# A change to a kernel

A Trainium2 kernel in Tile. Each change is traced through the code before it is run; then its result is given, and at the end why.

## The inputs

From the reference program:

~~~python
D_MODEL = 2048
BATCH = 1
SEQ = 512
DEPTH = 2
MIX_WIDTH = 2048
CONV_WIDTH = 1024
CONV_KERNEL = 31
MOBA_HEADS = 8
MOBA_HEAD_DIM = 128
MOBA_WIDTH = MOBA_HEADS * MOBA_HEAD_DIM
MOBA_BLOCK = 256
MOBA_TOPK = 3
MOBA_QCHUNK = 32
EVEN_IN = 3 * CONV_WIDTH + 4 * MOBA_WIDTH
DSA_HEADS = 16
DSA_HEAD_DIM = 128
DSA_WIDTH = DSA_HEADS * DSA_HEAD_DIM
Q_LORA = 512
KV_LORA = 256
IDX_HEADS = 16
IDX_DIM = 64
DSA_TOPK_MAX = 256
DSA_QCHUNK = 128
ODD_IN = Q_LORA + KV_LORA + IDX_DIM + IDX_HEADS + DSA_WIDTH
N_EVEN = (DEPTH + 1) // 2
N_ODD = DEPTH // 2
EPS = 1e-6
kernel_name = 'hybrid_conformer_moba_dsa_block'
_drawn_inputs = setup_inputs
def setup_inputs(seed: int = 0) -> dict:
    key = jax.random.key(seed)
    ks = jax.random.split(key, 24)
    f32 = jnp.float32
    out_mult = (2.0 * DEPTH) ** -0.5
    def w(k, shape, fan_in, mult=1.0):
        return jax.random.normal(k, shape, f32) * (mult * fan_in ** -0.5)
    def gain(k, shape):
        return 1.0 + 0.02 * jax.random.normal(k, shape, f32)
    def bias(k, shape):
        return 0.02 * jax.random.normal(k, shape, f32)
    return {
        'x': jax.random.normal(ks[0], (BATCH, SEQ, D_MODEL), f32),
        'even_norm': gain(ks[1], (N_EVEN, D_MODEL)),
        'even_w_in': w(ks[2], (N_EVEN, D_MODEL, EVEN_IN), D_MODEL),
        'even_b_glu': bias(ks[3], (N_EVEN, 2 * CONV_WIDTH)),
        'even_w_dw': w(ks[4], (N_EVEN, CONV_KERNEL, CONV_WIDTH), CONV_KERNEL),
        'even_b_dw': bias(ks[5], (N_EVEN, CONV_WIDTH)),
        'even_conv_ln_g': gain(ks[6], (N_EVEN, CONV_WIDTH)),
        'even_conv_ln_b': bias(ks[7], (N_EVEN, CONV_WIDTH)),
        'even_w_pw': w(ks[8], (N_EVEN, CONV_WIDTH, CONV_WIDTH), CONV_WIDTH),
        'even_b_pw': bias(ks[9], (N_EVEN, CONV_WIDTH)),
        'even_w_out': w(ks[10], (N_EVEN, MIX_WIDTH, D_MODEL), MIX_WIDTH, out_mult),
        'odd_norm': gain(ks[11], (N_ODD, D_MODEL)),
        'odd_w_in': w(ks[12], (N_ODD, D_MODEL, ODD_IN), D_MODEL),
        'odd_q_norm': gain(ks[13], (N_ODD, Q_LORA)),
        'odd_w_qb': w(ks[14], (N_ODD, Q_LORA, DSA_WIDTH), Q_LORA),
        'odd_kv_norm': gain(ks[15], (N_ODD, KV_LORA)),
        'odd_w_uk': w(ks[16], (N_ODD, DSA_HEADS, DSA_HEAD_DIM, KV_LORA), DSA_HEAD_DIM),
        'odd_w_uv': w(ks[17], (N_ODD, DSA_HEADS, KV_LORA, DSA_HEAD_DIM), KV_LORA),
        'odd_w_iq': w(ks[18], (N_ODD, Q_LORA, IDX_HEADS * IDX_DIM), Q_LORA),
        'odd_ik_ln_g': gain(ks[19], (N_ODD, IDX_DIM)),
        'odd_ik_ln_b': bias(ks[20], (N_ODD, IDX_DIM)),
        'odd_w_out': w(ks[21], (N_ODD, DSA_WIDTH, D_MODEL), DSA_WIDTH, out_mult),
        'final_norm': gain(ks[22], (D_MODEL,)),
    }
def setup_inputs(seed=0):
    import zlib
    import numpy as np
    out = dict(_drawn_inputs(seed))
    spreads = {}
    factors = {'even_norm': 8.0,
     'even_b_glu': 8.0,
     'even_b_dw': 8.0,
     'even_conv_ln_g': 8.0,
     'even_conv_ln_b': 8.0,
     'even_b_pw': 8.0,
     'odd_norm': 6.607,
     'odd_q_norm': 8.0,
     'odd_kv_norm': 8.0,
     'odd_ik_ln_g': 8.0,
     'odd_ik_ln_b': 8.0,
     'final_norm': 2.824}
    for name, (base, spread) in spreads.items():
        noise = np.random.default_rng([zlib.crc32(name.encode()), seed]).standard_normal(out[name].shape)
        drawn = base * np.exp(spread * noise) if base else spread * noise
        out[name] = jnp.asarray(drawn.astype(out[name].dtype))
    for name, factor in factors.items():
        out[name] = (out[name] * factor).astype(out[name].dtype)
    return out
~~~

## The kernel

This version passes the check below. Parts that the changes do not touch are left out, as marked.

~~~python
from contextlib import ExitStack
import concourse.bass as bass
import concourse.tile as tile
from concourse import mybir
F32 = mybir.dt.float32
F32R = mybir.dt.float32r
I32 = mybir.dt.int32
AF = mybir.ActivationFunctionType
OP = mybir.AluOpType
PSUM = bass.MemoryType.PSUM
DRAM = bass.MemoryType.DRAM
P = 128
T = 512
NT = T // P
DM = 2048
KC = DM // P
CW = 1024
NCW = CW // P
TAPS = 31
HE = 8
HO = 16
# ... lines 22 to 30 stand in the diff
BIG = 3.0e38
OUT = -3.4e38
CUT = -3.3e38
def f32(ap):
    return ap.bitcast(F32)
class Builder:
    def __init__(self, tc, ctx, d, out):
        self.tc = tc
        self.nc = tc.nc
        self.d = d
        self.out = out
        self.t = 30.0
        p = lambda name, **k: ctx.enter_context(tc.tile_pool(name=name, bufs=1, **k))
        self.sb = p("sb")
        self.ps = p("ps", space=PSUM)
        self.dr = p("dr", space=DRAM)
        self.n = 0
        self.marks = []
    def at(self, t):
        self.tc.cur_priority = int(1000 * max(t, 1.0))
# ... lines 51 to 57 stand in the diff
    def psum(self, tag):
        return self.ps.tile([P, 512], F32, tag="ps" + tag, name=self.name("ps" + tag), bufs=self.PB[tag])
    def const(self, name, shape, dt=F32):
        return self.sb.tile(list(shape), dt, tag="k_" + name, name=name, bufs=1)
    def mm3(self, ps, lh, ll, rh, rl, start, stop, first=False):
        mm = self.nc.tensor.matmul
        if first:
            mm(ps, lh, rh, start=start, stop=False)
            mm(ps, lh, rl, start=False, stop=False)
            return mm(ps, ll, rh, start=False, stop=stop)
        i = mm(ps, lh, rl, start=start, stop=False)
        mm(ps, ll, rh, start=False, stop=False)
        mm(ps, lh, rh, start=False, stop=stop)
        return i
    def split(self, src, th, tl, scale=None):
        nc = self.nc
        if scale is None:
            i = nc.scalar.activation(th, src, AF.Copy)
            nc.vector.tensor_tensor(tl, src, f32(th), op=OP.subtract)
        else:
# ... lines 78 to 120 stand in the diff
                for i, (wh, wl) in enumerate(w):
                    ws = slice((k - k0) * P, (k - k0 + 1) * P)
                    self.mm3(ps[i], wh[:, ws], wl[:, ws], xh, xl, k == 0, k == KC - 1, first=k < 4)
        self.t = t0 + 22
        return ps
    def colsum(self, src, rows=P, m=P):
        ps = self.psum("o")
        self.nc.tensor.matmul(ps[:m, :], self.ones[:rows, :m], src, start=True, stop=True)
        return ps[:m, :]
    def inv_rms(self, dst, sq, n, rows=P, t=None, cs=range(NT), gap=1.0):
        nc = self.nc
        at = (lambda o: None) if t is None else (lambda o: self.at(t + gap * o))
        at(0)
        sq = sq if isinstance(sq, list) else [sq]
        m = len(cs)
        ps = self.psum("o")
        for i, c in enumerate(cs):
            for j, a in enumerate(sq):
# ... lines 139 to 162 stand in the diff
        for c in range(NT):
            w = P * (c + 1)
            self.at(ts(c))
            ps = self.psum("s")
            cs = slice(c * P, (c + 1) * P)
            self.mm3(ps[:, :w], q[0][:, cs], q[1][:, cs], k[0][:, :w], k[1][:, :w], True, True)
            p = self.s(ptag)
            mn, sm = self.s("col", (P, 1)), self.s("col", (P, 1))
            nc.vector.tensor_tensor_reduce(out=p[:, :w], in0=ps[:, :w], in1=bias(c), scale=1.0, scalar=-OUT,
                                           op0=OP.add, op1=OP.min, accum_out=mn)
            nc.scalar.activation(p[:, :w], p[:, :w], AF.Exp, bias=mn, scale=-1.0, accum_out=sm)
            nc.vector.reciprocal(sm, sm)
            nc.vector.tensor_scalar(p[:, :w], p[:, :w], sm, None, op0=OP.mult)
            self.at(tt(c))
            if c == 0:
                px = [self.psum("x") for _ in range(3)]
            for j in range(c + 1):
                b, o = BLOCK[j]
                o += (c - j) * P
                nc.tensor.transpose(px[b][:, o:o + P], p[:, j * P:(j + 1) * P], self.ident)
        parts = []
        for b in (0, 1):
            ph, pl = self.s("pt", dt=F32R), self.s("pt", dt=F32R)
            self.split(px[b], ph, pl)
            parts.append((ph, pl))
        hl = self.s("pt", dt=F32R)
        self.split(px[2][:, :256], hl[:, :256], hl[:, 256:])
        parts.append((hl[:, :256], hl[:, 256:]))
        self.at(tv)
        po = self.psum("o")
        for j in range(NT):
            b, o = BLOCK[j]
            vh, vl = v(j)
            n = T - j * P
            self.mm3(po[:, j * P:], vh, vl, parts[b][0][:, o:o + n], parts[b][1][:, o:o + n], j == 0, j == NT - 1)
        return po
    def setup(self):
# ... lines 200 to 205 left out
        ps = self.psum("o")
# ... lines 207 to 210 left out
        self.ident = self.const("ident", (P, P))
        nc.vector.tensor_scalar(self.ident, jp, 0.0, None, op0=OP.is_equal)
# ... lines 213 to 220 left out
        self.at(0.5)
        nc.scalar.dma_start(self.xg, d["xg"])
        self.at(30)
        nc.sync.dma_start(self.cst, d["cst"])
        self.r = self.const("r", (P, T))
    def c(self, key, i=0, rows=P):
        o = COLS[key] + i
        return self.cst[:rows, o:o + 1]
    def load_x(self):
        nc, d = self.nc, self.d
        self.xs = []
        raw = []
# ... lines 233 to 242 stand in the diff
        with self.tc.issue_after(last):
            for k in range(KC):
                self.at(38 + 0.6 * k)
                sq = acc if k == 0 else self.s("tmp")
                nc.scalar.activation(sq, raw[k], AF.Square)
                if k:
                    nc.vector.tensor_tensor(acc, acc, sq, op=OP.add)
        self.inv_rms(self.r, acc, DM, t=54)
        self.at(self.t)
    def conv_in(self):
# ... lines 253 to 255 left out
        for n in range(NCW):
            if n == 0:
                pg, pv = self.gemm_pair(d["w_in"][NCW], d["w_in"][0])
                self.at(self.t)
            else:
                pg = self.gemm(d["w_in"][NCW + n], self.xs, tag="x" if n == 1 else "g")
            sg = self.s("tmp")
            nc.vector.tensor_tensor(sg, pg, self.r, op=OP.mult)
            nc.scalar.activation(sg, sg, AF.Sigmoid, bias=self.c("b_glu", NCW + n))
            if n:
                pv = self.gemm(d["w_in"][n], self.xs)
            va = self.s("tmp")
            nc.vector.tensor_tensor(va, pv, self.r, op=OP.mult)
            u = self.s("u", (P, TAPS - 1 + T))
# ... lines 270 to 280 stand in the diff
                    nc.vector.tensor_scalar(y, u[:, :T], self.c("w_dw", n * TAPS), self.c("b_dw", n),
                                            op0=OP.mult, op1=OP.add)
                else:
                    nc.vector.scalar_tensor_tensor(y, u[:, i:i + T], self.c("w_dw", n * TAPS + i), y,
                                                   op0=OP.mult, op1=OP.add)
            self.cy.append(y)
    def conv_norm(self, t):
        nc = self.nc
        def step():
            nonlocal t
            t += 1.8
            self.at(t)
        acc = self.s("row")
# ... lines 294 to 299 left out
        nc.scalar.activation(mu, self.colsum(acc), AF.Copy, scale=1.0 / CW)
# ... lines 301 to 304 left out
        acc = self.s("row")
        for n in range(NCW):
            step()
            sq = self.s("u") if n else acc
            nc.scalar.activation(sq, self.cy[n], AF.Square)
            if n:
                nc.vector.tensor_tensor(acc, acc, sq, op=OP.add)
        rs = self.s("row")
        t = self.inv_rms(rs, acc, CW, t=t + 4)
        for n in range(NCW):
            step()
            nc.vector.tensor_tensor(self.cy[n], self.cy[n], rs, op=OP.mult)
        t += 3
        for n in range(NCW):
            self.at(t + 0.1 * n)
            nc.scalar.activation(self.cy[n], self.cy[n], AF.Silu, scale=self.c("ln_g", n), bias=self.c("ln_b", n))
# ... lines 321 to 327 stand in the diff
            for w in range(3):
                ps = self.gemm(d["w_in"][(3 + w) * NCW + h], self.xs)
                z = self.s("tmp")
                if w == 0:
                    nc.vector.scalar_tensor_tensor(z, ps, -SCALE, self.r, op0=OP.mult, op1=OP.mult)
                else:
                    nc.vector.tensor_tensor(z, ps, self.r, op=OP.mult)
                if w == 2:
                    self.at(self.t + 2.5)
                    px = self.psum("x")
                    for j in range(NT):
                        nc.tensor.transpose(px[:, j * P:(j + 1) * P], z[:, j * P:(j + 1) * P], self.ident)
                    z = px
                zh, zl = self.s("T", dt=F32R), self.s("T", dt=F32R)
                self.split(z, zh, zl)
                parts.append((zh, zl))
            q, k, v = parts
            po = self.attention(q, k, lambda j: (v[0][:, j * P:(j + 1) * P], v[1][:, j * P:(j + 1) * P]),
                                lambda c: self.cmask[:, T - P * (c + 1):],
                                lambda c: th + 23 + 1.3 * c, lambda c: th + 32 + 1.3 * c, th + 42)
            ps = self.gemm(d["w_in"][6 * NCW + h], self.xs)
# ... lines 349 to 399 stand in the diff
        for i, z in enumerate(zs):
            if i == 0:
                nc.scalar.activation(acc, z, AF.Square)
            else:
                sq = self.s("u")
                nc.scalar.activation(sq, z, AF.Square)
                nc.vector.tensor_tensor(acc, acc, sq, op=OP.add)
        rs = self.s("row")
        self.inv_rms(rs, acc, n)
        parts = []
        for i, z in enumerate(zs):
            nc.vector.scalar_tensor_tensor(z, z, self.c(key, i), rs, op0=OP.mult, op1=OP.mult)
            zh, zl = self.s(tag, dt=F32R), self.s(tag, dt=F32R)
            self.split(z, zh, zl)
            parts.append((zh, zl))
        return parts
    def scaled(self, n, tag):
        ps = self.gemm(self.d["w_in2"][n], self.xs)
        z = self.s(tag)
        self.nc.vector.tensor_tensor(z, ps, self.r, op=OP.mult)
# ... lines 420 to 437 stand in the diff
        nc.scalar.activation(sq[:DI, :], ik[:DI, :], AF.Square)
        rs = self.s("row")
        self.inv_rms(rs, sq, DI, DI)
        nc.vector.scalar_tensor_tensor(ik[:DI, :], ik[:DI, :], self.c("ik_g", 0, DI), rs[:DI, :],
                                       op0=OP.mult, op1=OP.mult)
        nc.vector.tensor_scalar(ik[:DI, :], ik[:DI, :], self.c("ik_b", 0, DI), None, op0=OP.add)
        nc.sync.dma_start(ik[DI:, :], ik[:DI, :])
        lo, hi = slice(0, DI), slice(DI, P)
        ilh, ihl = self.s("T", dt=F32R), self.s("T", dt=F32R)
        nc.scalar.activation(ihl[lo, :], ik[lo, :], AF.Copy)
        nc.scalar.activation(ilh[hi, :], ik[hi, :], AF.Copy)
        nc.vector.tensor_tensor(ilh[lo, :], ik[lo, :], f32(ihl[lo, :]), op=OP.subtract)
        nc.vector.tensor_tensor(ihl[hi, :], ik[hi, :], f32(ilh[hi, :]), op=OP.subtract)
        h0, zh = self.s("T", dt=F32R), self.s("T", dt=F32R)
        nc.vector.memset(f32(h0[hi, :]), 0.0)
        nc.vector.memset(f32(zh[lo, :]), 0.0)
        nc.scalar.activation(h0[lo, :], ik[lo, :], AF.Copy)
        nc.scalar.activation(zh[hi, :], ik[hi, :], AF.Copy)
        gates = []
# ... lines 457 to 475 stand in the diff
                cross, main = (ilh, h0) if e == 0 else (ihl, zh)
                for c in range(1, NT):
                    w = P * (c + 1)
                    cs = slice(c * P - KTOP, (c + 1) * P - KTOP)
                    px = self.psum("s")
                    nc.tensor.matmul(px[:, :w], iq[:, cs], cross[:, :w], start=True, stop=False)
                    nc.tensor.matmul(px[:, :w], iq[:, cs], main[:, :w], start=False, stop=True)
                    rl = self.s("tmp")
                    nc.scalar.activation(rl[:, :w], px[:, :w], AF.Relu)
                    if h == 0:
                        nc.vector.tensor_scalar(sc[c][:, :w], rl[:, :w], iw[:, c, h:h + 1], None, op0=OP.mult)
# ... lines 487 to 497 left out
        for r in range(KTOP // 8):
            self.at(tk)
            tk += TKP
            m8 = [self.s("m8", (P, 8)) for _ in range(1, NT)]
            for c in range(1, NT):
                nc.vector.max(m8[c - 1], sc[c][:, :P * (c + 1)])
            for c in range(1, NT):
                a = sc[c][:, :P * (c + 1)]
                nc.vector.match_replace(out=a, in_to_replace=m8[c - 1], in_values=a, imm_value=OUT)
        for c in range(1, NT):
            a = sc[c][:, :P * (c + 1)]
            nc.vector.tensor_scalar(a, a, CUT, BIG, op0=OP.is_gt, op1=OP.mult)
        while len(gates) < HO:
            gate()
        def bias(c):
            return self.cmask[:, T - P:] if c == 0 else sc[c][:, :P * (c + 1)]
        self.ys = []
# ... lines 515 to 522 stand in the diff
                ps = self.psum("g")
                for a in range(2):
                    c = 2 * b + a
                    for k in range(2):
# ... lines 527 to 547 stand in the diff
                    else:
                        self.split(ps, zh, zl)
                    parts.append((zh, zl))
                k, q = parts
# ... lines 552 to 617 stand in the diff
def _columns():
# ... lines 619 to 625 stand in the diff
NCOLS = _columns()
def body(tc, d, out):
    with ExitStack() as ctx:
        b = Builder(tc, ctx, d, out)
        b.setup()
        b.load_x()
        b.even()
        b.odd()
        b.final()
    return b
def layout(inputs):
    import numpy as np
    I = {k: np.asarray(v) for k, v in inputs.items()}
    cont = np.ascontiguousarray
    def tiles(w):
# ... lines 641 to 651 stand in the diff
    a["w_iq"] = tiles(I["odd_w_iq"][0])
    qb = tiles(I["odd_w_qb"][0]).reshape(HO // 2, 2, P, 512).transpose(0, 2, 1, 3).reshape(HO // 2, P, 1024)
# ... lines 654 to 660 stand in the diff
    a["cst"] = cont(np.concatenate([
# ... lines 662 to 668 stand in the diff
    import numpy as np
# ... lines 670 to 681 stand in the diff
~~~

## The check

Each version is built for the chip and then run in the instruction-level simulator with its race detector on. The run must end, and the outputs must be finite and agree with the reference within bounds. A version can fail by a data race, a semaphore race, a deadlock, NaN or inf, wrong values, a read of memory that it has not written, or a refusal by the build. The simulator fills memory that was never written with NaN and refuses most reads of bytes that still belong to an earlier tile. Tile gives a tile its slot at its first write; tiles of one tag take their slots in the order in which the code first writes them, while other ready work may be reordered; a deadlock over slots is found when the kernel is built.

## Change 1, to the kernel above

~~~diff
--- before.py
+++ after.py
@@ -22,9 +22,10 @@
 HI = 16
 DI = 64
 KTOP = 128
+H = T // 2
 TKP = 4.0
 GI = 4
-PIECE = 512
+PIECE = 1024
 EPS = 1e-6
 SCALE = 128.0 ** -0.5
 IWS = 1.0 / 32.0
@@ -51,7 +52,7 @@
     def name(self, s):
         self.n += 1
         return f"{s}_{self.n}"
-    BUFS = dict(A1=16, A2=16, G=8, Y=16, T=8, C=8, tmp=4, p=2, wr=4, wh=3, wl=3, u=2, pt=8, row=2, col=24, m8=6)
+    BUFS = dict(Z=56, T=8, sc=3, tmp=4, p=2, W=11, u=2, pt=8, row=2, col=24, m8=6)
     def s(self, tag, shape=(P, T), dt=F32):
         return self.sb.tile(list(shape), dt, tag=tag, name=self.name(tag), bufs=self.BUFS[tag])
     PB = dict(g=2, s=2, x=3, o=1)
@@ -78,43 +79,145 @@
             i = nc.scalar.activation(th, src, AF.Copy, scale=scale)
             nc.vector.scalar_tensor_tensor(tl, src, scale, f32(th), op0=OP.mult, op1=OP.subtract)
         return getattr(i, "ins", i)
-    LEAD = 8.0
-    def weights(self, dram, t, tags=("wr", "wh", "wl"), queue=None):
-        n = dram.shape[-1]
+    LEAD = 10.0
+    def raw(self, dram, t):
         self.at(t - self.LEAD)
-        raw = self.s(tags[0], (P, PIECE))
-        wh = self.s(tags[1], (P, PIECE), F32R)
-        wl = self.s(tags[2], (P, PIECE), F32R)
-        (queue or self.nc.sync).dma_start(raw[:, :n], dram)
-        self.split(raw[:, :n], wh[:, :n], wl[:, :n])
+        w = self.s("W", (P, PIECE))[:, :dram.shape[-1]]
+        self.nc.sync.dma_start(w, dram)
+        return w
+    def parts(self, raw):
+        n = raw.shape[-1]
+        wh, wl = [self.s("W", (P, PIECE), F32R)[:, :n] for _ in range(2)]
+        self.split(raw, wh, wl)
         return wh, wl
-    STEP = 0.65
+    def weights(self, dram, t):
+        return self.parts(self.raw(dram, t))
+    STEP = 0.68
+    def gemms(self, drams, xs, tags, m=P, n=T, order=None):
+        nk = len(xs)
+        ps = [self.psum(tag) for tag in tags]
+        per = PIECE // P
+        t = self.t
+        for k0 in range(0, nk, per):
+            k1 = min(k0 + per, nk)
+            ks = [k for k in (order or range(nk)) if k0 <= k < k1]
+            for dram, p in zip(drams, ps):
+                wh, wl = self.weights(dram[:, k0 * m:k1 * m], t)
+                for k in ks:
+                    self.at(t)
+                    ws = slice((k - k0) * m, (k - k0 + 1) * m)
+                    xh, xl = xs[k]
+                    self.mm3(p[:m, :n], wh[:, ws], wl[:, ws], xh, xl, k0 == 0 and k == ks[0], k1 == nk and k == ks[-1])
+                    t += self.STEP
+        self.t = t
+        self.at(t)
+        return ps
     def gemm(self, dram, xs, m=P, tag="g", n=T):
-        nk = len(xs)
-        ps = self.psum(tag)
-        t0 = self.t
-        per = PIECE // P
-        cuts = list(range(0, nk, per)) + [nk]
-        for k0, k1 in zip(cuts, cuts[1:]):
-            nkk = k1 - k0
-            wh, wl = self.weights(dram[:, k0 * m:(k0 + nkk) * m], t0 + self.STEP * k0)
-            for k in range(nkk):
-                self.at(t0 + self.STEP * (k0 + k))
-                xh, xl = xs[k0 + k]
-                i = self.mm3(ps[:m, :n], wh[:, k * m:(k + 1) * m], wl[:, k * m:(k + 1) * m], xh, xl,
-                         k0 + k == 0, k0 + k == nk - 1)
-                if k0 + k == 0:
-                    self.marks.append((i.ins.name, t0))
-        self.t = t0 + self.STEP * nk
-        self.at(self.t)
-        return ps
+        return self.gemms([dram], xs, [tag], m, n)[0]
+    def op(self, src):
+        z = self.s("Z", dt=F32R)
+        self.split(src, z[:, :H], z[:, H:])
+        return z
+    def operands(self, b11, b12, b21, b22, plain=True):
+        nc = self.nc
+        ta, tb = self.s("p"), self.s("p")
+        t1, t2, t3, t4 = ta[:, :H], ta[:, H:], tb[:, :H], tb[:, H:]
+        nc.vector.tensor_tensor(t3, b22, b12, op=OP.subtract)
+        nc.vector.tensor_tensor(t1, b11, b12, op=OP.subtract)
+        nc.vector.scalar_tensor_tensor(t2, t1, -1.0, b22, op0=OP.mult, op1=OP.subtract)
+        nc.vector.scalar_tensor_tensor(t4, t2, -1.0, b21, op0=OP.mult, op1=OP.subtract)
+        o = dict(t3=self.op(t3))
+        if plain:
+            o["b11"] = self.op(b11)
+            o["b21"] = self.op(b21)
+        for key, src in (("t4", t4), ("t1", t1), ("t2", t2), ("b22", b22)):
+            o[key] = self.op(src)
+        return o
+    def unit(self, dw, ys, xt, tags):
+        nc = self.nc
+        td, tb = tags
+        t = self.t
+        Q = PIECE // T
+        KH = len(ys)
+        def piece(i, j, q):
+            return self.raw(dw[i][j][:, q * PIECE:(q + 1) * PIECE], t)
+        def product(ps, key, w, q):
+            nonlocal t
+            wh, wl = w
+            for kk in range(Q):
+                k = Q * q + kk
+                y = ys[k][key]
+                for m in range(2):
+                    self.at(t)
+                    ms = slice(m * P, (m + 1) * P)
+                    ml = slice(H + m * P, H + (m + 1) * P)
+                    ws = slice(kk * T, (kk + 1) * T)
+                    self.mm3(ps[m], y[:, ms], y[:, ml], wh[:, ws], wl[:, ws], k == 0 and key != "t2", k == KH - 1)
+                    t += self.STEP
+        def add(i, j, ps, op=OP.add):
+            for m in range(2):
+                x = xt[i][2 * j + m]
+                nc.vector.tensor_tensor(x, x, ps[m], op=op)
+        two = lambda tag: [self.psum(tag), self.psum(tag)]
+        D, A = two(td), two("g")
+        for q in range(KH // Q):
+            a11, a21 = piece(0, 0, q), piece(1, 0, q)
+            w1 = self.parts(a11)
+            nc.vector.tensor_tensor(a21, a21, a11, op=OP.add)
+            w3 = self.parts(a21)
+            product(A, "b11", w1, q)
+            product(D, "t3", w3, q)
+        self.at(t)
+        add(1, 1, D, OP.subtract)
+        add(0, 0, A)
+        B = two(tb)
+        for q in range(KH // Q):
+            product(B, "b21", self.parts(piece(0, 1, q)), q)
+        self.at(t)
+        add(0, 0, B)
+        D = two(td)
+        for q in range(KH // Q):
+            product(D, "t4", self.parts(piece(1, 1, q)), q)
+        self.at(t)
+        add(1, 0, D, OP.subtract)
+        E, F = two(tb), two(td)
+        for q in range(KH // Q):
+            a21, a22, a11, a12 = piece(1, 0, q), piece(1, 1, q), piece(0, 0, q), piece(0, 1, q)
+            nc.vector.tensor_tensor(a21, a21, a22, op=OP.add)
+            w1 = self.parts(a21)
+            nc.vector.tensor_tensor(a11, a11, a21, op=OP.add)
+            w2 = self.parts(a11)
+            nc.vector.tensor_tensor(a12, a12, a11, op=OP.add)
+            w4 = self.parts(a12)
+            product(E, "t1", w1, q)
+            product(A, "t2", w2, q)
+            product(F, "b22", w4, q)
+        self.t = t
+        self.at(t)
+        for m in range(2):
+            s = self.s("tmp")
+            nc.scalar.activation(s, E[m], AF.Copy)
+            nc.vector.tensor_tensor(s, s, A[m], op=OP.add)
+            for x, ps, op in ((xt[1][m], A[m], OP.subtract), (xt[1][2 + m], s, OP.subtract), (xt[0][2 + m], s, OP.add)):
+                nc.vector.tensor_tensor(x, x, ps, op=op)
+        for m in range(2):
+            x = xt[0][2 + m]
+            nc.vector.tensor_tensor(x, x, F[m], op=OP.add)
     def gemm_pair(self, da, db):
+        nc = self.nc
         ps = [self.psum("g"), self.psum("s")]
         t0 = self.t
         cuts = (0, 1, 4, 8, 12, 16)
         for k0, k1 in zip(cuts, cuts[1:]):
-            w = [self.weights(dram[:, k0 * P:k1 * P], t0 + 1.3 * k0 if k0 else 9.5, ("C", "T", "pt"),
-                              None if k0 else self.nc.scalar) for dram in (da, db)]
+            w = []
+            n = (k1 - k0) * P
+            for dram in (da, db):
+                self.at(t0 + 1.3 * k0 - 8 if k0 else 1.5)
+                raw = self.s("Z")[:, :n]
+                (nc.sync if k0 else nc.scalar).dma_start(raw, dram[:, k0 * P:k1 * P])
+                wh, wl = self.s("T", dt=F32R)[:, :n], self.s("pt", dt=F32R)[:, :n]
+                self.split(raw, wh, wl)
+                w.append((wh, wl))
             for k in range(k0, k1):
                 self.at(t0 + 1.3 * k)
                 xh, xl = self.xs[k]
@@ -139,24 +242,33 @@
                 nc.tensor.matmul(ps[:, i:i + 1], a[:rows, c * P:(c + 1) * P], self.ones[:rows, 0:1],
                                  start=j == 0, stop=j == len(sq) - 1)
         at(2)
-        v, y, r = [self.s("m8", (P, 8))[:, :m] for _ in range(3)]
-        nc.vector.tensor_scalar(v, ps[:, :m], 1.0 / n, EPS, op0=OP.mult, op1=OP.add)
+        r = self.root(ps[:, :m], n)
+        at(6)
+        ps = self.spread(r, at)
+        if dst is None:
+            return ps
+        nc.scalar.activation(dst, ps, AF.Copy)
+        return None if t is None else t + 11
+    def root(self, sq, n):
+        nc = self.nc
+        v, y, r = [self.s("m8", (P, 8))[:, :sq.shape[-1]] for _ in range(3)]
+        nc.vector.tensor_scalar(v, sq, 1.0 / n, EPS, op0=OP.mult, op1=OP.add)
         nc.scalar.activation(y, v, AF.Sqrt)
         nc.vector.reciprocal(y, y)
         nc.vector.tensor_tensor(r, y, y, op=OP.mult)
         nc.vector.scalar_tensor_tensor(r, r, -0.5, v, op0=OP.mult, op1=OP.mult)
         nc.vector.scalar_tensor_tensor(r, r, 1.5, y, op0=OP.add, op1=OP.mult)
+        return r
+    def spread(self, r, at=lambda o: None):
+        nc = self.nc
+        m = r.shape[-1]
         dg = self.s("u")
-        at(6)
         for i in range(m):
             nc.vector.tensor_scalar(dg[:, i * P:(i + 1) * P], self.ident, r[:, i:i + 1], None, op0=OP.mult)
         at(9)
         ps = self.psum("o")
         nc.tensor.matmul(ps[:, :m * P], self.ones, dg[:, :m * P], start=True, stop=True)
-        if dst is None:
-            return ps
-        nc.scalar.activation(dst, ps, AF.Copy)
-        return None if t is None else t + 11
+        return ps
     def attention(self, q, k, v, bias, ts, tt, tv, ptag="p"):
         nc = self.nc
         px = []
@@ -233,10 +345,9 @@
         acc = self.s("row")
         for k in range(KC):
             self.at(12 + 1.3 * k if k else 1)
-            x = self.s("Y")
+            x = self.s("Z")
             nc.sync.dma_start(x, d["xT"][:, k, :])
-            tag = "A1" if k < 8 else "A2"
-            xh, xl = self.s(tag, dt=F32R), self.s(tag, dt=F32R)
+            xh, xl = self.s("Z", dt=F32R), self.s("Z", dt=F32R)
             last = self.split(x, xh, xl, self.xg[:, k:k + 1])
             self.xs.append((xh, xl))
             raw.append(x)
@@ -270,11 +381,11 @@
             nc.vector.memset(u[:, :TAPS - 1], 0.0)
             nc.vector.scalar_tensor_tensor(u[:, TAPS - 1:], va, self.c("b_glu", n), sg, op0=OP.add, op1=OP.mult)
             pa = self.gemm(d["w_in"][2 * NCW + n], self.xs, tag="x" if n == 0 else "g")
-            g = self.s("G")
+            g = self.s("Z")
             nc.vector.tensor_tensor(g, pa, self.r, op=OP.mult)
             nc.scalar.activation(g, g, AF.Silu)
             self.ag.append(g)
-            y = self.s("C")
+            y = self.s("Z")
             for i in range(TAPS):
                 self.at(self.t + 10 + 1.6 * i)
                 if i == 0:
@@ -321,7 +432,7 @@
     def even(self):
         nc, d = self.nc, self.d
         self.conv_in()
-        self.ys = [None] * KC
+        ybs = []
         for h in range(HE):
             th = self.t
             parts = []
@@ -349,51 +460,72 @@
             g = self.s("T")
             nc.vector.tensor_tensor(g, ps, self.r, op=OP.mult)
             nc.scalar.activation(g, g, AF.Silu)
-            y = self.s("tmp")
+            y = self.s("Z")
             nc.vector.tensor_tensor(y, po, g, op=OP.mult)
-            yh, yl = self.s("Y", dt=F32R), self.s("Y", dt=F32R)
-            self.split(y, yh, yl)
-            self.ys[NCW + h] = (yh, yl)
+            ybs.append(y)
             self.t += 5.3
             if h == 1:
                 self.conv_norm(self.t)
         self.at(self.t - 5)
         cs = []
         for n in range(NCW):
-            ch, cl = self.s("A1" if n < 4 else "A2", dt=F32R), self.s("A1" if n < 4 else "A2", dt=F32R)
+            ch, cl = self.s("T", dt=F32R), self.s("pt", dt=F32R)
             self.split(self.cy[n], ch, cl)
             cs.append((ch, cl))
+        ys = []
         for n in range(NCW):
             ps = self.gemm(d["w_pw"][n], cs)
             y = self.s("tmp")
             nc.vector.scalar_tensor_tensor(y, ps, self.c("b_pw", n), self.ag[n], op0=OP.add, op1=OP.mult)
-            yh, yl = self.s("G", dt=F32R), self.s("T", dt=F32R)
-            self.split(y, yh, yl)
-            self.ys[n] = (yh, yl)
-        ys = self.ys[NCW:] + self.ys[:NCW]
-        self.x1 = []
-        self.xs = []
-        acc = self.s("row")
-        for n in range(KC):
-            self.at(self.t - 10)
-            x = self.s("tmp")
-            nc.sync.dma_start(x, d["xT"][:, n, :])
-            ps = self.gemm(d["w_out"][n], ys)
-            nc.vector.tensor_tensor(x, x, ps, op=OP.add)
-            tag = "A1" if n < 8 else "A2"
-            xh, xl = self.s(tag, dt=F32R), self.s(tag, dt=F32R)
-            self.split(x, xh, xl, self.c("odd_norm", n))
-            self.xs.append((xh, xl))
-            keep = self.dr.tile([P, T], F32, tag=f"x1_{n}", name=f"x1_{n}", bufs=1)
-            nc.sync.dma_start(keep, x)
-            self.x1.append(keep)
-            if n == 0:
-                nc.scalar.activation(acc, x, AF.Square)
-            else:
-                sq = self.s("u")
-                nc.scalar.activation(sq, x, AF.Square)
-                nc.vector.tensor_tensor(acc, acc, sq, op=OP.add)
-        self.inv_rms(self.r, acc, DM)
+            ys.append(self.operands(ybs[n][:, :H], ybs[n][:, H:], y[:, :H], y[:, H:]))
+        self.x1 = {}
+        self.xs = [None] * KC
+        self.order = [*range(8), *range(12, 16), *range(8, 12)]
+        sums = self.const("sums1", (P, 16))
+        pre = []
+        for u in range(2):
+            xt = self.tokens(u, lambda c, i: d["x"][c * P:(c + 1) * P, i * T:(i + 1) * T], ("T", "pt")[u])
+            self.unit(d["w_out"][u], ys, xt, ("sx", "xs")[u])
+            t = self.t
+            for i in (1, 0):
+                for c in range(NT):
+                    x = xt[i][c]
+                    self.at(t + (2 if u else 8))
+                    j = 2 * u + i
+                    keep = self.dr.tile([P, T], F32, tag=f"x1_{c}_{j}", name=f"x1_{c}_{j}", bufs=1)
+                    nc.sync.dma_start(keep, x)
+                    self.x1[c, j] = keep
+                    sq = self.s("u")
+                    nc.scalar.activation(sq, x, AF.Square, accum_out=sums[:, 4 * j + c:4 * j + c + 1])
+                for f in range(4):
+                    n = 8 * u + 4 * i + f
+                    self.at(t + (2 + f if u else 24 + 4 * i + f))
+                    px = self.psum("o")
+                    for c in range(NT):
+                        nc.tensor.transpose(px[:, c * P:(c + 1) * P], xt[i][c][:, f * P:(f + 1) * P], self.ident)
+                    xh, xl = self.s("Z", dt=F32R), self.s("Z", dt=F32R)
+                    self.split(px, xh, xl, self.c("odd_norm", n))
+                    self.xs[n] = (xh, xl)
+        self.at(self.t + 6)
+        v = self.total(sums)
+        nc.scalar.activation(self.r, self.spread(self.root(v, DM)), AF.Copy)
+        self.at(self.t)
+    def tokens(self, u, dram, tag):
+        xt = []
+        self.at(self.t - 8)
+        for i in range(2):
+            xt.append([])
+            for c in range(NT):
+                x = self.s(tag)
+                self.nc.sync.dma_start(x, dram(c, 2 * u + i))
+                xt[i].append(x)
+        return xt
+    def total(self, sums):
+        nc = self.nc
+        v = self.s("m8", (P, 8))
+        nc.vector.tensor_tensor(v, sums[:, :8], sums[:, 8:], op=OP.add)
+        nc.vector.tensor_tensor(v[:, :4], v[:, :4], v[:, 4:], op=OP.add)
+        return v[:, :4]
     def normed(self, zs, n, key, tag):
         nc = self.nc
         acc = self.s("row")
@@ -420,18 +552,24 @@
         return z
     def odd(self):
         nc, d = self.nc, self.d
-        cq = self.normed([self.scaled(n, "C") for n in range(4)], 512, "q_norm", "G")
-        ckv = self.normed([self.scaled(4 + n, "C") for n in range(2)], 256, "kv_norm", "T")
+        zq = []
+        for ps in self.gemms([d["w_in2"][n] for n in range(3)], self.xs, "ggs", order=self.order):
+            z = self.s("pt")
+            nc.vector.tensor_tensor(z, ps, self.r, op=OP.mult)
+            zq.append(z)
+        zq.append(self.scaled(3, "pt"))
+        cq = self.normed([z for z in zq], 512, "q_norm", "Z")
+        ckv = self.normed([self.scaled(4 + n, "pt") for n in range(2)], 256, "kv_norm", "T")
         m = DI + HI
         ps = self.gemm(d["w_ikw"], self.xs, m=m)
-        z = self.s("C")
+        z = self.s("sc")
         nc.vector.tensor_tensor(z[:m, :], ps[:m, :], self.r[:m, :], op=OP.mult)
         iw = self.const("iw", (P, NT, HI))
         px = self.psum("x")
         for c in range(NT):
             nc.tensor.transpose(px[:, c * P:c * P + m], z[:m, c * P:(c + 1) * P], self.ident[:m, :m])
             nc.vector.tensor_scalar(iw[:, c, :], px[:, c * P + DI:c * P + m], IWS, None, op0=OP.mult)
-        ik = self.s("C")
+        ik = self.s("sc")
         mu = self.colsum(z[:DI, :], DI, DI)
         nc.vector.scalar_tensor_tensor(ik[:DI, :], mu, -1.0 / DI, z[:DI, :], op0=OP.mult, op1=OP.add)
         sq = self.s("u")
@@ -457,19 +595,19 @@
         def gate():
             n = len(gates)
             ps = self.gemm(d["w_in2"][6 + n], self.xs)
-            g = self.s("Y")
+            g = self.s("Z")
             nc.vector.tensor_tensor(g, ps, self.r, op=OP.mult)
             nc.scalar.activation(g, g, AF.Silu)
             gates.append(g)
         gate()
         gate()
-        sc = {c: self.s("C") for c in range(1, NT)}
+        sc = {c: self.s("sc") for c in range(1, NT)}
         for i in range(HI // 2):
             ps = self.gemm(d["w_iq"][i], [(a[:, KTOP:], b[:, KTOP:]) for a, b in cq], n=T - KTOP)
             for e in range(2):
                 h = 2 * i + e
                 own, other = (lo, hi) if e == 0 else (hi, lo)
-                iq = self.s("C", dt=F32R)
+                iq = self.s("pt", dt=F32R)
                 n = T - KTOP
                 nc.scalar.activation(iq[own, :n], ps[own, :n], AF.Copy)
                 nc.vector.tensor_tensor(iq[other, :n], ps[own, :n], f32(iq[own, :n]), op=OP.subtract)
@@ -515,8 +653,7 @@
         D = 9.9
         for pair in range(HO // 2):
             t0 = self.t
-            wv, wk, wq0, wq1 = [self.weights(d["w_qk"][pair, :, 512 * i:512 * (i + 1)], t0 + (0, 2.6, 3.9, 12.5)[i])
-                                for i in range(4)]
+            (wkv, wq) = [self.weights(d["w_qk"][pair, :, PIECE * i:PIECE * (i + 1)], t0 + (0, 3.9)[i]) for i in range(2)]
             self.at(t0)
             v = []
             for b in range(2):
@@ -527,21 +664,23 @@
                         cs = slice(c * P, (c + 1) * P)
                         ws = slice(256 * k, 256 * (k + 1))
                         self.mm3(ps[:, 256 * a:256 * (a + 1)], ckv[k][0][:, cs], ckv[k][1][:, cs],
-                                 wv[0][:, ws], wv[1][:, ws], k == 0, k == 1)
-                vh, vl = self.s("A2", dt=F32R), self.s("A2", dt=F32R)
-                self.split(ps, vh, vl)
-                v.append((vh, vl))
+                                 wkv[0][:, ws], wkv[1][:, ws], k == 0, k == 1)
+                w = self.s("W", (P, PIECE), F32R)
+                self.split(ps, w[:, :T], w[:, T:])
+                v.append((w[:, :T], w[:, T:]))
+            keep, rest = self.s("Z"), self.s("tmp")
             for e in range(2):
                 h = 2 * pair + e
                 th = t0 + D * e + (0 if e else 2.6)
                 parts = []
-                for i, (w, xs, o) in enumerate(((wk, ckv, 256 * e), ((wq0, wq1)[e], cq, 0))):
+                for i, (w, xs, o) in enumerate(((wkv, ckv, 512 + 256 * e), (wq, cq, 512 * e))):
                     self.at(th + 1.3 * i)
                     ps = self.psum("g")
                     for k in range(len(xs)):
                         ws = slice(o + P * k, o + P * (k + 1))
                         self.mm3(ps, w[0][:, ws], w[1][:, ws], xs[k][0], xs[k][1], k == 0, k == len(xs) - 1)
-                    zh, zl = self.s("A2", dt=F32R), self.s("A2", dt=F32R)
+                    z = self.s("W", (P, PIECE), F32R)
+                    zh, zl = z[:, :T], z[:, T:]
                     if i:
                         nc.scalar.activation(zh, ps, AF.Copy, scale=-SCALE)
                         nc.vector.scalar_tensor_tensor(zl, ps, -SCALE, f32(zh), op0=OP.mult, op1=OP.subtract)
@@ -552,66 +691,50 @@
                 def vj(j):
                     o = 256 * (j % 2) + P * e
                     return v[j // 2][0][:, o:o + P], v[j // 2][1][:, o:o + P]
-                po = self.attention(q, k, vj, bias, lambda c: th + 6.5 + 1.2 * c, lambda c: th + 12 + 1.2 * c, th + 19, "C")
-                y = self.s("tmp")
-                nc.vector.tensor_tensor(y, po, gates[h], op=OP.mult)
-                yh, yl = self.s("Y", dt=F32R), self.s("A1", dt=F32R)
-                self.split(y, yh, yl)
-                self.ys.append((yh, yl))
+                po = self.attention(q, k, vj, bias, lambda c: th + 6.5 + 1.2 * c, lambda c: th + 12 + 1.2 * c, th + 19, "T")
+                for half, y in enumerate((keep, rest)):
+                    hs = slice(half * H, (half + 1) * H)
+                    nc.vector.tensor_tensor(y[:, e * H:(e + 1) * H], po[:, hs], gates[h][:, hs], op=OP.mult)
+            o = self.operands(keep[:, :H], rest[:, :H], keep[:, H:], rest[:, H:], plain=False)
+            self.ys.append((keep, o))
             self.t = t0 + 2 * D
     def final(self):
         nc, d = self.nc, self.d
-        late = 3
-        x2, x1 = [], []
-        acc = self.s("row")
-        lasts = []
-        def take(n, x, ps, hs):
-            nc.vector.tensor_tensor(x[:, hs], x[:, hs], ps, op=OP.add)
-            sq = self.s("u") if n else acc
-            nc.scalar.activation(sq[:, hs], x[:, hs], AF.Square)
-            if n == KC - 1:
-                lasts.append(sq)
-            elif n:
-                nc.vector.tensor_tensor(acc[:, hs], acc[:, hs], sq[:, hs], op=OP.add)
-            nc.scalar.activation(x2[n][:, hs], x[:, hs], AF.Copy, scale=self.c("final_norm", n))
-        for n in range(KC):
-            self.at(self.t - 10)
-            x = self.s("tmp")
-            nc.sync.dma_start(x, self.x1[n])
-            x1.append(x)
-            x2.append(self.s("G" if n < 8 else "C"))
-            if n < KC - late:
-                take(n, x, self.gemm(d["w_out2"][n], self.ys), slice(0, T))
-        ws = []
-        for i in range(late):
-            for k0 in range(0, KC, PIECE // P):
-                n = KC - late + i
-                ws.append(self.weights(d["w_out2"][n, :, k0 * P:k0 * P + PIECE],
-                                       self.t + 5.2 * i + 0.325 * k0, ("wr",) + (("A2", "A2") if i < 2 else ("T", "T"))))
+        ys = []
+        for k, (keep, o) in enumerate(self.ys):
+            self.at(self.t - 6 + k)
+            o["b11"] = self.op(keep[:, :H])
+            self.at(self.t + k)
+            o["b21"] = self.op(keep[:, H:])
+            ys.append(o)
+        self.at(self.t)
+        fn = [self.s(tag) for tag in ("sc", "sc", "sc", "row")]
+        for j in range(4):
+            nc.sync.dma_start(fn[j], d["fn"][:, j * T:(j + 1) * T])
         warm = self.s("m8", (P, 8))
         nc.scalar.activation(warm, self.ones[:, :8], AF.Sqrt)
-        H = T // 2
-        for half in range(2):
-            hs = slice(half * H, (half + 1) * H)
-            for i in range(late):
-                n = KC - late + i
-                ps = self.psum("g")
-                for k in range(KC):
-                    self.at(self.t + 0.325 * k)
-                    wh, wl = ws[i * 4 + k // 4]
-                    o = slice(k % 4 * P, (k % 4 + 1) * P)
-                    yh, yl = self.ys[k]
-                    self.mm3(ps[:, :H], wh[:, o], wl[:, o], yh[:, hs], yl[:, hs], k == 0, k == KC - 1)
-                self.t += 5.2
-                self.at(self.t)
-                take(n, x1[n], ps[:, :H], hs)
-            r = self.inv_rms(None, [acc, lasts[half]], DM, t=None if half else self.t + 2, gap=0.5,
-                             cs=range(half * NT // 2, (half + 1) * NT // 2))
-            for n in range(0, KC, 2):
-                o = self.s(("wr", "wh", "wl")[n // 2 % 3], (P, PIECE))
-                for i in range(2):
-                    nc.vector.tensor_tensor(o[:, i * H:(i + 1) * H], x2[n + i][:, hs], r[:, :H], op=OP.mult)
-                nc.sync.dma_start(self.out[:, n:n + 2, hs], o.rearrange("p (n t) -> p n t", t=H))
+        sums = self.const("sums2", (P, 16))
+        xa = {}
+        for u in range(2):
+            xt = self.tokens(u, lambda c, j: self.x1[c, j], ("pt", "T")[u])
+            self.unit(d["w_out2"][u], ys, xt, ("sx", "xs")[u])
+            for i in (1, 0):
+                for c in range(NT):
+                    x = xt[i][c]
+                    j = 2 * u + i
+                    sq = self.s("u")
+                    nc.scalar.activation(sq, x, AF.Square, accum_out=sums[:, 4 * j + c:4 * j + c + 1])
+                    nc.vector.tensor_tensor(x, x, fn[j], op=OP.mult)
+                    xa[c, j] = x
+        r = self.root(self.total(sums), DM)
+        for c in range(NT):
+            for j in range(4):
+                x = xa[c, j]
+                if j % 2:
+                    nc.scalar.activation(x, x, AF.Copy, scale=r[:, c:c + 1])
+                else:
+                    nc.vector.tensor_scalar(x, x, r[:, c:c + 1], None, op0=OP.mult)
+                nc.sync.dma_start(self.out[c * P:(c + 1) * P, j * T:(j + 1) * T], x)
 BLOCK = ((0, 0), (1, 0), (2, 0), (1, 384))
 COLS = {}
 TCKW = dict(schedule_with_timeline_sim=True)
@@ -619,7 +742,7 @@
     o = 0
     for key, n in (("b_glu", 2 * NCW), ("b_dw", NCW), ("w_dw", NCW * TAPS), ("ln_g", NCW),
                    ("ln_b", NCW), ("b_pw", NCW), ("odd_norm", KC), ("q_norm", 4), ("kv_norm", 2),
-                   ("final_norm", KC), ("ik_g", 1), ("ik_b", 1)):
+                   ("ik_g", 1), ("ik_b", 1)):
         COLS[key] = o
         o += n
     return o
@@ -641,11 +764,14 @@
         k, n = w.shape
         return cont(w.reshape(k // P, P, n // P, P).transpose(2, 1, 0, 3)).reshape(n // P, P, k)
     a = {}
+    a["x"] = I["x"][0]
     a["xT"] = cont(I["x"][0].T.reshape(KC, P, T).transpose(1, 0, 2))
     a["w_in"] = tiles(I["even_w_in"][0])
     a["w_pw"] = tiles(I["even_w_pw"][0])
+    def quarters(w):
+        return cont(w.reshape(2, 8, P, 2, 2, T).transpose(3, 4, 0, 2, 1, 5)).reshape(2, 2, 2, P, 8 * T)
     wo = I["even_w_out"][0]
-    a["w_out"] = tiles(np.concatenate([wo[CW:], wo[:CW]], axis=0))
+    a["w_out"] = quarters(np.concatenate([wo[CW:], wo[:CW]], axis=0))
     w2 = I["odd_w_in"][0]
     a["w_in2"] = tiles(np.concatenate([w2[:, :768], w2[:, 848:]], axis=1))
     a["w_ikw"] = cont(w2[:, 768:848].reshape(KC, P, 80).transpose(1, 0, 2)).reshape(P, KC * 80)
@@ -654,7 +780,8 @@
     uk = I["odd_w_uk"][0].reshape(HO // 2, 2, P, 2, P).transpose(0, 4, 1, 3, 2).reshape(HO // 2, P, 512)
     uv = I["odd_w_uv"][0].reshape(HO // 2, 2, 2, P, P).transpose(0, 3, 2, 1, 4).reshape(HO // 2, P, 512)
     a["w_qk"] = cont(np.concatenate([uv, uk, qb], axis=2))
-    a["w_out2"] = tiles(I["odd_w_out"][0])
+    a["w_out2"] = quarters(I["odd_w_out"][0].reshape(8, 2, P, DM).transpose(1, 0, 2, 3).reshape(DM, DM))
+    a["fn"] = cont(np.broadcast_to(I["final_norm"], (P, DM)))
     col = lambda v: v.reshape(-1, P).T
     a["xg"] = cont(col(I["even_norm"][0]))
     pad = lambda v: np.concatenate([v, v]).reshape(P, 1)
@@ -662,7 +789,7 @@
         col(I["even_b_glu"][0]), col(I["even_b_dw"][0]),
         I["even_w_dw"][0].reshape(TAPS, NCW, P).transpose(2, 1, 0).reshape(P, NCW * TAPS),
         col(I["even_conv_ln_g"][0]), col(I["even_conv_ln_b"][0]), col(I["even_b_pw"][0]), col(I["odd_norm"][0]),
-        col(I["odd_q_norm"][0]), col(I["odd_kv_norm"][0]), col(I["final_norm"]),
+        col(I["odd_q_norm"][0]), col(I["odd_kv_norm"][0]),
         pad(I["odd_ik_ln_g"][0]), pad(I["odd_ik_ln_b"][0])], axis=1))
     return a
 def kernel(**inputs):
@@ -670,12 +797,11 @@
     import concourse.bacc as bacc
     from concourse.bass_utils import run_bass_kernel_spmd
     arrays = {f"in_{k}": v for k, v in layout(inputs).items()}
-    nc = bacc.Bacc("TRN2", target_bir_lowering=False, num_devices=1)
+    nc = bacc.Bacc("TRN2", target_bir_lowering=False, num_devices=1, dynamic_dma_scratch_size=1024)
     d = {k[3:]: nc.dram_tensor(k, v.shape, mybir.dt.from_np(v.dtype), kind="ExternalInput").ap()
          for k, v in arrays.items()}
-    out = nc.dram_tensor("outT", (P, KC, T), F32, kind="ExternalOutput").ap()
+    out = nc.dram_tensor("outT", (T, DM), F32, kind="ExternalOutput").ap()
     with tile.TileContext(nc, **TCKW) as tc:
         body(tc, d, out)
     r = run_bass_kernel_spmd(nc, [arrays], core_ids=[0])
-    o = r.results[0]["outT"]
-    return np.ascontiguousarray(o.transpose(2, 1, 0)).reshape(1, T, DM)
+    return np.asarray(r.results[0]["outT"]).reshape(1, T, DM)
~~~

### Trace

**Step 1. Hunks in order.**
- Constants: `H = 256`; `PIECE` goes from 512 to 1024, so a `W` tile is 4096 B per partition.
- `BUFS`: tags A1, A2, G, Y, C, wr, wh, wl go; `Z=56`, `sc=3`, `W=11` come.
- `raw`/`parts`/`gemms` replace `weights`/`gemm`; `op`, `operands`, `unit` (a seven-product scheme) are new; `gemm_pair` stages in Z, T, pt.
- `inv_rms` is cut into `root` and `spread`; `load_x` and `conv_in` use Z.
- `even`: eight `operands`, two `unit` calls, DRAM `x1`, transposes into Z. `tokens` and `total` are new.
- `odd`: tags pt, sc, Z, W; `keep` in Z, `rest` in tmp; `operands(plain=False)`.
- `final`: adds b11 and b21, runs two `unit` calls, normalises in token layout.
- Layout: `quarters`, `fn`, `x`; DMA scratch 1024; output shape (T, DM).

**Step 2. Space.** Does SBUF hold it? Z 114688, T 16384, sc 6144, tmp 8192, p 4096, W 45056, u 4352 (542 floats padded), pt 16384, row 4096, col 768, m8 192: 220352. Constants visible: r 2048, ident 512, ones about 512, cst 320 × 4 = 1280, cmask about 2048, xg 64, iw 256, sums 128: 6848. The total is 227200. Against 229376 − 1024, about 228,200, roughly 1,000 B remain, if the argument means bytes per partition. Some constants of `setup` are left out, so this does not settle as a refusal.

**Step 3. Weight layout.** `quarters` turns (kh, kk, P, u, i, T) into [u][i][kh][P][kk·T]. So `dw[i][j]` has output half i and input half j, and piece q holds k = 2q, 2q+1. `y[:, ms]` selects 128 tokens, `ml` their low part at offset H. `xt[i][2 * j + m]` is output half i, token chunk 2j+m. The indices agree.

**Step 4. PSUM in `unit`, u = 0.** D takes s0, s1; A takes g0, g1 and stays allocated; B takes two of the three x; the second D takes s again after its subtract; E takes x, F takes s. A is read by `add(0, 0, A)` and then continued by "t2" with start false. The PSUM page of the Trainium skill allows a synchronised read in mid-accumulation, and no later start falls in A's bank. On the hardware, that closes.

**Step 5. Algebra.** The operands are t3 = b22−b12, t1 = b11−b12, t2 = b12−b11−b22, t4 = b11−b12+b22−b21. With S = A21+A22:
- A ends as A11·b11 + (A11+S)·t2, E is S·t1, so s = A11(b12−b22) − S·b22.
- C12 = s + (A12+A11+S)·b22 = A11b12 + A12b22, correct.
- C22 = −(A11+A21)t3 − s = A21b12 + A22b22, correct.
- C21 = −A22·t4 − A = A21(b11+b22−b12) + A22b21 + A11(b22−b12).

The excess in C21 is (A11+A21)·t3, the first D. Is it subtracted anywhere? The first D goes only to `add(1, 1, D, OP.subtract)`. Then `D = two(td)` takes fresh tiles, and the "t4" product starts with `k == 0 and key != "t2"`, true, so it overwrites. A scalar trial with A11 = b22 = 1 and all else 0 gives C21 = 1 where 0 is due. If the kernel runs, a quarter of each projection is wrong by a full product term.

**Step 6. Z in `even`.** Load takes 48 (16 raw, 32 parts). `gemm_pair` raws and then g and y take the eight unused slots, then reuse the raw slots as the squares and splits finish. Later there are 32 xs + 8 g + 8 cy + 8 ybs = 56. For the operands, xs and cy free 40. At n = 7, 55 are available once `ag[7]` is consumed, and `ybs[7]` is released after t3, t1 and `op(b11)` read it; the last op reads `y[:, H:]` in tmp. The need is exactly 56, and it fits. After u = 0 the new xs wait for t3 and b11 of u = 1's first loop, which free 16; u = 1 takes its tokens from pt and so does not wait on those xs. No cycle here.

**Step 7. W in `unit`.** The last loop first-writes four raw and six parts, 10 of 11; a new q waits on products whose operands are ready. In `odd` the two weight pairs take raw plus two each, and the raws are released after the split. No stall by itself.

**Step 8. Z in `odd`.** xs 32, cq 8, gates 16 = 56. Each pair writes keep and five operands (t3, t4, t1, t2, b22) and releases two gates after its products. By pair 7 the need is 48 against 32 + 16, met because the gates of pair 7 are read before its operands are written. After pair 7, cq is dead: 8 keeps + 40 operands = 48 held, 8 free.

**Step 9. Z in `final`.** The loop does
`o["b11"] = self.op(keep[:, :H])` and `o["b21"] = self.op(keep[:, H:])`.
Each trip takes two slots and then releases one keep. k = 0: 8 free, two taken, one back, 7 free. k = 3 ends with 4. k = 6 ends with 1. At k = 7, b11 takes the last. Then b21 needs a slot while its own source `keep[7]` is still held: 40 + 15 operands + 1 keep = 56, and this is the 57th.

Can any of the 55 operands be released first? Every key is read in both `unit` calls, so a release needs a product of u = 1. Among the first u = 1 products, "b11" needs A in tag g, whose two slots stay with u = 0's A until its last reads. "t3" needs D in tag x. There u = 0's B holds two of three x slots until `add(0, 0, B)`, which needs the product over all eight b21, the missing one included. u = 0's E comes before that D in tag order; E[0] could take the third slot, but E[1] cannot. So D of u = 1 never gets its tiles.

The cycle is b21[7] → a free Z slot → u = 1 products → release of u = 0's B → b21[7]. `keep[7]` cannot go early, since the waiting split is its last reader. Reordering cannot help: all those edges are data or slots.

**Step 10. Remaining places.** `root` and `spread` keep the old arithmetic. `total` halves 16 sums to 8, then to 4 by token chunk c, matching `4 * j + c`. `fn` sits in sc ×3 and row; sc is dead by then. The output layout agrees with `reshape(1, T, DM)`.

**Step 11. Weighing.** These faults stand: a slot cycle on Z in `final`, certain on every schedule and met when the kernel is built, and a missing product in C21, which shows only if a run ends. A space refusal is possible but rests on unseen constants. The forecast is a deadlock over slots, with wrong values behind it.

Verdict before the run: it deadlocks (chance of passing: 3 in 100).

### Result

The version deadlocked.

~~~text
DeadlockException: Deadlock detected!
Tile Z_2314_11478 (needed by I-11479, InstActivation from kernel.py::76) is waiting for a slot of tag 'Z' of pool 'sb' (bufs=56); all of that tag's slots are held by Z_1755_9423, Z_1756_9426, Z_1757_9429, Z_1758_9432, Z_1759_9435, Z_1832_9708, Z_1833_9711, Z_1834_9714, Z_1835_9717, Z_1836_9720, Z_1909_9993, Z_1910_9996, Z_1911_9999, Z_1912_10002, Z_1913_10005, Z_1986_10278, Z_1987_10281, Z_1988_10284, Z_1989_10287, Z_1990_10290, Z_2063_10563, Z_2064_10566, Z_2065_10569, Z_2066_10572, Z_2067_10575, Z_2140_10848, Z_2141_10851, Z_2142_10854, Z_2143_10857, Z_2144_10860, Z_2217_11133, Z_2218_11136, [cut]
Tile psx_2385_11817 (needed by I-11846, InstMatmult from kernel.py::69) is waiting for a slot of tag 'psx' of pool 'ps' (bufs=3); all of that tag's slots are held by psx_2356_11664, psx_2357_11665, psx_2384_11816.
Tile W_2415_11953 (needed by I-11955, InstTensorTensor from kernel.py::77) is waiting for a slot of tag 'W' of pool 'sb' (bufs=11); all of that tag's slots are held by W_2368_11722, W_2369_11723, W_2392_11829, W_2393_11830, W_2402_11888, W_2403_11889, W_2410_11942, W_2411_11944, W_2412_11947, W_2413_11948, W_2414_11952.
If the tiles on a line above must be live at the same time, raise bufs= for their tag or give some of them another tag.
  line 804, in kernel: with tile.TileContext(nc, **TCKW) as tc:
~~~

## Why change 1 failed

Another version passed the same check. Against the failing version (the hunks that bear on the fault; 3 others are left out):

~~~diff
--- before.py
+++ after.py
@@ -114,8 +114,8 @@
         return ps
     def gemm(self, dram, xs, m=P, tag="g", n=T):
         return self.gemms([dram], xs, [tag], m, n)[0]
-    def op(self, src):
-        z = self.s("Z", dt=F32R)
+    def op(self, src, tag="Z"):
+        z = self.s(tag, dt=F32R)
         self.split(src, z[:, :H], z[:, H:])
         return z
     def operands(self, b11, b12, b21, b22, plain=True):
@@ -152,35 +151,38 @@
                     ms = slice(m * P, (m + 1) * P)
                     ml = slice(H + m * P, H + (m + 1) * P)
                     ws = slice(kk * T, (kk + 1) * T)
-                    self.mm3(ps[m], y[:, ms], y[:, ml], wh[:, ws], wl[:, ws], k == 0 and key != "t2", k == KH - 1)
+                    self.mm3(ps[m], y[:, ms], y[:, ml], wh[:, ws], wl[:, ws], k == 0, k == KH - 1)
                     t += self.STEP
         def add(i, j, ps, op=OP.add):
             for m in range(2):
                 x = xt[i][2 * j + m]
                 nc.vector.tensor_tensor(x, x, ps[m], op=op)
         two = lambda tag: [self.psum(tag), self.psum(tag)]
-        D, A = two(td), two("g")
+        p1, p7 = two(tags[0]), two(tags[1])
         for q in range(KH // Q):
             a11, a21 = piece(0, 0, q), piece(1, 0, q)
             w1 = self.parts(a11)
             nc.vector.tensor_tensor(a21, a21, a11, op=OP.add)
             w3 = self.parts(a21)
-            product(A, "b11", w1, q)
-            product(D, "t3", w3, q)
+            product(p1, "b11", w1, q)
+            product(p7, "t3", w3, q)
         self.at(t)
-        add(1, 1, D, OP.subtract)
-        add(0, 0, A)
-        B = two(tb)
+        s1, s7 = [[self.s("tmp"), self.s("tmp")] for _ in range(2)]
+        for m in range(2):
+            nc.scalar.activation(s1[m], p1[m], AF.Copy)
+            nc.scalar.activation(s7[m], p7[m], AF.Copy)
+        add(0, 0, s1)
+        p2 = two(tags[2])
         for q in range(KH // Q):
-            product(B, "b21", self.parts(piece(0, 1, q)), q)
+            product(p2, "b21", self.parts(piece(0, 1, q)), q)
         self.at(t)
-        add(0, 0, B)
-        D = two(td)
+        add(0, 0, p2)
+        p4 = two(tags[0])
         for q in range(KH // Q):
-            product(D, "t4", self.parts(piece(1, 1, q)), q)
+            product(p4, "t4", self.parts(piece(1, 1, q)), q)
         self.at(t)
-        add(1, 0, D, OP.subtract)
-        E, F = two(tb), two(td)
+        add(1, 0, p4, OP.subtract)
+        p5, p6, p3 = [two(tags[i]) for i in (1, 2, 0)]
         for q in range(KH // Q):
             a21, a22, a11, a12 = piece(1, 0, q), piece(1, 1, q), piece(0, 0, q), piece(0, 1, q)
             nc.vector.tensor_tensor(a21, a21, a22, op=OP.add)
@@ -189,20 +191,23 @@
             w2 = self.parts(a11)
             nc.vector.tensor_tensor(a12, a12, a11, op=OP.add)
             w4 = self.parts(a12)
-            product(E, "t1", w1, q)
-            product(A, "t2", w2, q)
-            product(F, "b22", w4, q)
+            product(p5, "t1", w1, q)
+            product(p6, "t2", w2, q)
+            product(p3, "b22", w4, q)
         self.t = t
+        self.at(t - 4)
+        add(1, 1, p5, OP.subtract)
+        add(0, 1, p5)
         self.at(t)
         for m in range(2):
-            s = self.s("tmp")
-            nc.scalar.activation(s, E[m], AF.Copy)
-            nc.vector.tensor_tensor(s, s, A[m], op=OP.add)
-            for x, ps, op in ((xt[1][m], A[m], OP.subtract), (xt[1][2 + m], s, OP.subtract), (xt[0][2 + m], s, OP.add)):
-                nc.vector.tensor_tensor(x, x, ps, op=op)
+            nc.vector.tensor_tensor(s1[m], s1[m], p6[m], op=OP.add)
         for m in range(2):
-            x = xt[0][2 + m]
-            nc.vector.tensor_tensor(x, x, F[m], op=OP.add)
+            nc.vector.tensor_tensor(s7[m], s7[m], s1[m], op=OP.add)
+            for j in range(2):
+                x = xt[1][2 * j + m]
+                nc.vector.tensor_tensor(x, x, s7[m], op=OP.subtract)
+        add(0, 1, s1)
+        add(0, 1, p3)
     def gemm_pair(self, da, db):
         nc = self.nc
         ps = [self.psum("g"), self.psum("s")]
@@ -705,7 +710,7 @@
             self.at(self.t - 6 + k)
             o["b11"] = self.op(keep[:, :H])
             self.at(self.t + k)
-            o["b21"] = self.op(keep[:, H:])
+            o["b21"] = self.op(keep[:, H:], "T")
             ys.append(o)
         self.at(self.t)
         fn = [self.s(tag) for tag in ("sc", "sc", "sc", "row")]
@@ -716,8 +721,8 @@
         sums = self.const("sums2", (P, 16))
         xa = {}
         for u in range(2):
-            xt = self.tokens(u, lambda c, j: self.x1[c, j], ("pt", "T")[u])
-            self.unit(d["w_out2"][u], ys, xt, ("sx", "xs")[u])
+            xt = self.tokens(u, lambda c, j: self.x1[c, j], ("pt", "Z")[u])
+            self.unit(d["w_out2"][u], ys, xt, ("gsx", "sxg")[u])
             for i in (1, 0):
                 for c in range(NT):
                     x = xt[i][c]
~~~

The message names `Z_2314`, waited for by an Activation, which is the first half of a split. Counting names onward from it (four `fn`, `warm`, eight tokens, D, A, 24 `W` tiles) lands exactly on `psx_2356` and `psx_2357`, the two tiles of B in the first `unit` call of `final`. So `Z_2314` is `o["b21"]` of the last trip, `self.op(keep[:, H:])`.

At that moment tag Z holds 40 operands from `odd`, eight b11, seven b21 and `keep[7]`: 56 of 56. `keep[7]` is released only after this very split, and the other 55 only after the second `unit` call has read them. B cannot finish without b21[7]. It holds two of three x slots, so E[1] (`psx_2385`) waits. `W_2415` is downstream: `W_2368` and `W_2369` are B's last weight parts, kept for k = 7. The Z identities beyond the printed names come from the code, since the list is cut. The deciding rule, from the code, is that a slot returns only after its tile's last access.

The repair `self.op(keep[:, H:], "T")` puts b21 into T's eight slots. Each trip then takes one Z slot and returns one. `("pt", "Z")[u]` moves the second call's tokens off T into the eight Z slots left free. This cures the cycle.

On a chip. The build stops while the instructions are being ordered, so no program exists and nothing reaches a chip.

The trace in hindsight. Step 9 decided it; its counts hold: 8 free, 7, 4 and 1 after trips 0, 3 and 6, then a 57th tile. Its point that "E[1] cannot" take a slot is `psx_2385` in the message.

Step 7 is false for `final`: "a new q waits on products whose operands are ready". B's q = 3 parts, `W_2368` and `W_2369`, wait on b21[7], which is not ready.

Step 2 left space open on unseen constants; the printed hunks of the passing version show no change to `BUFS`, but three hunks are left out, so the point stays open.

Step 5's missing product recomputes as right (not run): the first D never reaches C21. The passing version mends this: `s7` copies `p7`, the t3 product that was the first D, adds s1 to it, and is subtracted for both j.

To carry over. When a loop fills a full tag while freeing one tile per trip, count the last trip with its source tile still held, and check whether any holder's last reader needs the tile being written.
